# A change to a kernel

A Trainium2 kernel in Tile. Each change is traced through the code before it is run; then its result is given, and at the end why.

## The inputs

From the reference program:

~~~python
D_MODEL = 1024
BATCH = 1
SEQ = 512
DEPTH = 1
DEC_BATCH = 1
DEC_SEQ = 64
PAST_LEN = 256
CHUNK = 64
ML_HEADS = 4
ML_DHEAD = D_MODEL // ML_HEADS
ML_WIDTH = ML_HEADS * ML_DHEAD
CONV_W = 4
ATT_HEADS = 16
ATT_DHEAD = D_MODEL // ATT_HEADS
ATT_WIDTH = ATT_HEADS * ATT_DHEAD
BAND_CHUNKS = 8
MAX_REL = 128
D_FF = ((8 * D_MODEL) // 3 + 127) // 128 * 128
ALPHA = (2.0 * DEPTH) ** 0.25
BETA = (8.0 * DEPTH) ** -0.25
LN_EPS = 1e-5
NEG_INF = -1e30
SEG_SIZES = (ML_WIDTH,) * 4 + (ML_HEADS,) * 2 + (ATT_WIDTH,) * 3 + (D_MODEL,) * 2
SPLIT_IDX = [int(s) for s in np.cumsum(SEG_SIZES)[:-1]]
IN_WIDTH = int(sum(SEG_SIZES))
kernel_name = 'hybrid_streaming_mlstm_bandattn_step'
~~~

The reference program's inputs, by name, type and shape:

~~~text
x_prompt: float32 [1, 512, 1024]
x_sample: float32 [1, 64, 1024]
state_ml_conv: float32 [1, 1, 3, 2048]
state_ml_C: float32 [1, 1, 4, 256, 256]
state_ml_n: float32 [1, 1, 4, 256]
state_ml_m: float32 [1, 1, 4]
cache_att_k: float32 [1, 1, 256, 16, 64]
cache_att_v: float32 [1, 1, 256, 16, 64]
w_in: float32 [1, 1024, 9224]
b_ml_i: float32 [1, 4]
b_ml_f: float32 [1, 4]
ml_conv_w: float32 [1, 4, 2048]
ml_conv_b: float32 [1, 2048]
ml_norm_g: float32 [1, 1024]
att_rel_bias: float32 [1, 16, 257]
w_ml_proj: float32 [1, 1024, 1024]
w_att_proj: float32 [1, 1024, 1024]
w_out: float32 [1, 1024, 1024]
ffn1_w_gu: float32 [1, 1024, 5632]
ffn1_w_down: float32 [1, 2816, 1024]
ffn2_w_gu: float32 [1, 1024, 5632]
ffn2_w_down: float32 [1, 2816, 1024]
ln1_g: float32 [1, 1024]
ln1_b: float32 [1, 1024]
ln2_g: float32 [1, 1024]
ln2_b: float32 [1, 1024]
ln3_g: float32 [1, 1024]
ln3_b: float32 [1, 1024]
~~~

## The kernel

This version passes the check below. Parts that the changes do not touch are left out, as marked.

~~~python
import heapq
from collections import deque
from contextlib import ExitStack
import concourse.bass as bass
import concourse.tile as tile
from concourse import mybir
from concourse.masks import make_identity
from concourse._compat import with_exitstack
F32 = mybir.dt.float32
F32R = mybir.dt.float32r
I32 = mybir.dt.int32
AF = mybir.ActivationFunctionType
ALU = mybir.AluOpType
PSUM = bass.MemoryType.PSUM
P = 128
NP_ = 512
NS = 64
T = NP_ + NS
D = 1024
KT = D // P
FF = 2816
FT = FF // P
HALVES_ = ((0, 256), (256, 320)), ((0, 320), (320, 256))
BLOCK2, BLOCK3 = (0, 128), (0, 128, 192)
BLOCKS_ = (BLOCK2, BLOCK3), (BLOCK3, BLOCK2)
NPAST = 256
ALPHA = 2.0 ** 0.25
EPS = 1e-5
NEG = -1e30
C_LN = 0
# ... lines 31 to 35 left out
class Order:
    def __init__(self):
        self.now = 0.0
        self.heap = []
        self.seq = 0
        self.bg = deque()
        self.bg_t = 0.0
# ... lines 43 to 45 left out
    def pop(self):
        t, _, fn = heapq.heappop(self.heap)
        self.now = max(self.now, t)
        fn()
    def tick(self):
        while self.heap and self.heap[0][0] <= self.now:
            self.pop()
        while self.bg and self.bg_t <= self.now:
            self.bg_t = self.now + self.bg[0][0]
            if next(self.bg[0][1], self) is self:
                self.bg.popleft()
    def force(self, cond):
        while not cond():
            if self.heap:
                self.pop()
            elif next(self.bg[0][1], self) is self:
                self.bg.popleft()
    def drain(self):
        while self.heap:
            self.pop()
@with_exitstack
def tile_layer(ctx: ExitStack, tc: tile.TileContext, ins, outs):
    nc = tc.nc
    PE, ACT, DVE, POOL, SP = nc.tensor, nc.scalar, nc.vector, nc.gpsimd, nc.sync
    ctx.enter_context(tc.manual_schedule(engines={mybir.EngineType.PE}))
    od = Order()
    HALVES, BLOCKS = list(HALVES_[0]), list(BLOCKS_[0])
    later = od.later
    const = ctx.enter_context(tc.tile_pool(name="const", bufs=1))
    wpool = ctx.enter_context(tc.tile_pool(name="wpool", bufs=2))
    slots = ctx.enter_context(tc.tile_pool(name="slots", bufs=24))
    psum = ctx.enter_context(tc.tile_pool(name="psum", bufs=4, space=PSUM))
    uid = [0]
    def hot(off):
        def wrap(fn):
            def run(*a, **k):
                with tc.high_priority(offset=off):
                    return fn(*a, **k)
            return run
        return wrap
    def nm(s):
        uid[0] += 1
        return f"{s}_{uid[0]}"
    def slot(dt, pool=None, tag="s", **kw):
        return (pool or slots).tile([P, T], dt, tag=tag, name=nm(tag), **kw)
    def bank(tag="aux"):
        return psum.tile([P, 512], F32, tag=tag, name=nm(tag))
    def f(ap):
        return ap.bitcast(F32)
# ... lines 95 to 102 stand in the diff
        mm(ps, wh, xh, start, False)
        mm(ps, wh, xl, False, False)
        mm(ps, wl, xh, False, stop)
    def transpose(out, in_, idn):
        PE.transpose(out, in_, idn)
        od.now += 110
    def act(out, in_, func=AF.Copy, **kw):
        ACT.activation(out, in_, func, **kw)
    def tt(out, a, b, op, eng=None):
        return (eng or DVE).tensor_tensor(out, a, b, op=op)
    def stt(out, a, s, b, op0, op1):
        DVE.scalar_tensor_tensor(out=out, in0=a, scalar=s, in1=b, op0=op0, op1=op1)
    def ts(out, a, s1, s2, op0, op1=None, eng=None):
        kw = {} if op1 is None else {"op1": op1}
        (eng or DVE).tensor_scalar(out=out, in0=a, scalar1=s1, scalar2=s2, op0=op0, **kw)
    def pround(out, in_):
        ts(out, in_, 1.0, 0.0, ALU.mult, ALU.add, eng=POOL)
    NWB = 4
# ... lines 121 to 126 stand in the diff
    CPF = (4, 5, 6, 7)
# ... lines 128 to 134 stand in the diff
        while True:
            c = wst["conv"]
            if wst["dma"] < min(len(plan), c + 2):
                i = wst["dma"]
                raws[i] = wpool.tile([P, 1024], F32, tag="wr", name=nm("wr"), bufs=2)
                src = plan[i][1]
# ... lines 141 to 147 stand in the diff
                if plan[c][0] == "if":
                    r3 = raw[:, :n].rearrange("p (k c) -> p k c", c=64)
                    h3 = hi.rearrange("p (k c) -> p k c", c=P)
                    act(h3[:, :, 0:64], r3)
                    tt(h3[:, :, 64:128], r3, f(h3[:, :, 0:64]), ALU.subtract)
                    parts[c] = (hi, None)
                else:
                    lo = wpool.tile([P, 1024], F32R, tag="wl", name=nm("wl"), bufs=NWB)
                    step = n if plan[c][0] not in PIECES else 512
                    for a in range(0, n, step):
                        act(hi[:, a:a + step], raw[:, a:a + step])
                        tt(lo[:, a:a + step], raw[:, a:a + step], f(hi[:, a:a + step]), ALU.subtract,
                           POOL if plan[c][0] in ON_POOL else DVE)
                    parts[c] = (hi, lo)
                wst["conv"] += 1
                continue
            return
    def take(key):
        c = wst["taken"]
        assert plan[c][0] == key, (plan[c][0], key)
        wst["taken"] += 1
        if wst["conv"] <= c:
            pump(1)
        assert c in parts
        later(300, pump)
        return c
    def done(c):
        del parts[c]
        wst["done"] += 1
        later(50, pump)
    NORMAL = (((0,), (0,)), ((0,), (1,)))
# ... lines 179 to 183 left out
    class Act:
        def __init__(self, parts_=None):
            self.p = parts_ or []
            self.ready = None
        def get(self, k, hf):
            if self.ready is not None:
                od.force(lambda: (k, hf) in self.ready)
            return self.p[k]
    def gemm(tiles, xs, cbs, passes=NORMAL, tags=None):
        ids = {}
        pss = {}
        last = {}
        for p, (tl, _) in enumerate(passes):
            for t in tl:
                last[t] = p
        for p, (tl, hl) in enumerate(passes):
            nch = len(tiles[tl[0]])
            k0 = 0
            for c in range(nch):
                for t in tl:
                    if (t, c) not in ids:
                        ids[t, c] = take(tiles[t][c][0])
                nk = tiles[tl[0]][c][1]
                for i in range(nk):
                    k = k0 + i
                    ww = slice(i * P, (i + 1) * P)
                    st, sp = k == 0, c == nch - 1 and i == nk - 1
                    for t in tl:
                        wh, wl = parts[ids[t, c]]
                        for hf in hl:
                            if (t, hf) not in pss:
                                pss[t, hf] = bank(tags[t] if tags else "mm")
                            xh, xl = xs.get(k, hf)
                            o = pss[t, hf][:, :HALVES[hf][1]]
                            mm(o, wh[:, ww], hs(xh, hf), st, False)
                            mm(o, wh[:, ww], hs(xl, hf), False, sp and wl is None)
                            if wl is not None:
                                mm(o, wl[:, ww], hs(xh, hf), False, sp)
                            od.tick()
                for t in tl:
                    if last[t] == p:
                        done(ids[t, c])
                k0 += nk
            for t in tl:
                for hf in hl:
                    cbs[t](hf, pss[t, hf][:, :HALVES[hf][1]])
    def one(key):
# ... lines 231 to 240 stand in the diff
    def plan_in(cols_):
        for c in cols_:
            plan.append((("in", c), w_in[c]))
    plan_ffn(1)
    plan_in((48, 40, 32))
    plan.append(("if", ins["w_if"]))
    for j in range(1, KT):
        plan_in((48 + j, 40 + j, 32 + j))
    plan_in(range(64, 72))
    plan += [(("ap", j), ins["w_ap"][j]) for j in range(KT)]
    for h in range(4):
        plan_in((8 + 2 * h, 9 + 2 * h, 2 * h, 2 * h + 1, 24 + 2 * h, 25 + 2 * h, 16 + 2 * h, 17 + 2 * h))
    plan_in(range(56, 64))
# ... lines 254 to 270 stand in the diff
        load_x(0, k0)
        SP.dma_start(w0[:, 1, ww], ins["w_gu1"][FT, :, ww])
    for k0 in range(0, KT, 2):
        load_x(1, k0)
    cols = const.tile([P, NCOL], F32, name="cols")
    SP.dma_start(cols, ins["cols"])
    one_ = const.tile([P, P], F32, name="one")
    POOL.memset(one_, 1.0)
    ident = const.tile([P, P], F32, name="ident")
    make_identity(nc, ident)
    ones_r = const.tile([P, P], F32R, name="ones_r")
    act(ones_r, one_, scale=1.0 / P)
    mhalf = const.tile([P, 8], F32, name="mhalf")
    POOL.memset(mhalf, -0.5)
    ones_d = const.tile([P, P], F32, name="ones_d")
    POOL.memset(ones_d, 1.0 / D)
    onec = const.tile([P, 1], F32, name="onec")
    POOL.memset(onec, 1.0 / D)
    def ccol(i):
        return cols[:, i:i + 1]
    idle = bank()
    for _ in range(WARM):
# ... lines 293 to 300 stand in the diff
            hi, lo = parts[c]
            act(hi[:, ww], w0[:, c, ww])
            tt(lo[:, ww], w0[:, c, ww], f(hi)[:, ww], ALU.subtract)
            if c < 2:
                split_x(0, k0 + c)
    for k in range(KT):
        split_x(1, k)
    first.close()
    def rsqrt_cols(pool, v, n, tag):
# ... lines 310 to 317 stand in the diff
            self.d = {}
            self.d0 = None
            self.out = Act([None] * KT)
            self.out.ready = set()
            self.prepared = set()
        def cb(self, j):
            return lambda hf, ps: self.collect(j, hf, ps)
        def half(self, j, hf):
            if j not in self.d:
                self.d[j] = slot(F32)
            return hs(self.d[j], hf)
        def residual(self, j, hf):
            dh = self.half(j, hf)
            xh, xl = self.xs.p[j]
            stt(dh, hs(f(xh), hf), self.scale, hs(self.c0, hf), ALU.mult, ALU.subtract)
            stt(dh, hs(f(xl), hf), self.scale, dh, ALU.mult, ALU.add)
            self.prepared.add((j, hf))
        def collect(self, j, hf, ps):
            dh = self.half(j, hf)
            if j == 0:
                xh, xl = self.xs.p[j]
                stt(dh, hs(f(xh), hf), self.scale, ps, ALU.mult, ALU.add)
                stt(dh, hs(f(xl), hf), self.scale, dh, ALU.mult, ALU.add)
                self.prepared.add((j, hf))
                later(2380, lambda: self.shift(hf, dh))
            else:
                od.force(lambda: (j, hf) in self.prepared)
                with tc.high_priority(offset=HOT):
                    tt(dh, ps, dh, ALU.add)
                    self.moments(j, hf, dh)
                if j < KT - 1:
                    self.residual(j + 1, hf)
        def shift(self, hf, dh):
            if self.d0 is None:
                self.d0 = slot(F32R)
            n = HALVES[hf][1]
            cp = bank()
            dr = hs(self.d0, hf)
            act(dr, dh)
            mm(cp[:, :n], ones_r, dr, True, True)
            act(hs(self.c0, hf), cp[:, :n])
            tt(dh, dh, hs(self.c0, hf), ALU.subtract)
            act(hs(self.s1, hf), dh)
            act(hs(self.s2, hf), dh, AF.Square)
            self.residual(1, hf)
        def moments(self, j, hf, dh):
            s1, s2 = hs(self.s1, hf), hs(self.s2, hf)
            sq = self.lp.tile([P, 320], F32, tag="sq", name=nm("sq"), bufs=2)[:, :HALVES[hf][1]]
            act(sq, dh, AF.Square)
            tt(s1, s1, dh, ALU.add)
            tt(s2, s2, sq, ALU.add)
            if j == KT - 1:
                later(L_STATS, lambda: self.stats(hf))
        def sums(self, hf, st, q, s):
            for i, t0 in enumerate(BLOCKS[hf]):
                c = 3 * q + i
                mm(st[:, c:c + 1], s[:, t0:t0 + P], onec, True, True)
        def stats(self, hf):
            lp = self.lp
            s1, s2 = hs(self.s1, hf), hs(self.s2, hf)
            n, nb = HALVES[hf][1], len(BLOCKS[hf])
            st, bc = bank(), bank()[:, :n]
            self.sums(hf, st, 0, s1)
            mm(bc, ones_d, s1, True, True)
            self.sums(hf, st, 1, s2)
            with tc.high_priority(offset=HOT):
                var = lp.tile([P, 3], F32, tag="var", name=nm("var"), bufs=2)[:, :nb]
                m2 = lp.tile([P, 3], F32, tag="m2", name=nm("m2"), bufs=2)[:, :nb]
                act(m2, st[:, 0:nb], AF.Square)
                stt(var, st[:, 3:3 + nb], self.eps, m2, ALU.add, ALU.subtract)
                rs, power = rsqrt_cols(lp, var, nb, f"rs{hf}")
                dg = lp.tile([P, 320], F32, tag="sq", name=nm("dg"), bufs=2)[:, :n]
                tt(dg[:, 0:2 * P].rearrange("p (b c) -> p b c", c=P), ident.unsqueeze(1).to_broadcast([P, 2, P]),
                   rs[:, 0:2].unsqueeze(2).to_broadcast([P, 2, P]), ALU.mult)
                if nb == 3:
                    ts(dg[:, 2 * P:], ident[:, 64:], rs[:, 2:3], None, ALU.mult)
            later(L_MEAN, lambda: self.centre(hf, bc, power))
            later(L_SPREAD, lambda: self.spread(hf, dg))
        def centre(self, hf, bc, power):
            mb = hs(self.c0, hf)
            act(mb, bc)
            with tc.issue_after(power.ins):
                for j in range(KT):
                    dh = hs(self.d[j], hf)
                    tt(dh, dh, mb, ALU.subtract, POOL if j in (CPF if self.final is not None and hf else CP) else DVE)
        def spread(self, hf, dg):
            rb = bank()[:, :HALVES[hf][1]]
            mm(rb, one_, dg, True, True)
            for j in range(KT):
                later(860 * j, lambda j=j: self.apply(j, hf, rb))
        def apply(self, j, hf, rb):
            if (j, 1) not in self.prepared:
                later(300, lambda: self.apply(j, hf, rb))
                return
            t0, n = HALVES[hf]
            dh = hs(self.d[j], hf)
            g = ccol(C_LN + self.gi * 16 + j)
            b_ = ccol(C_LN + self.gi * 16 + 8 + j)
            stt(dh, dh, g, rb, ALU.mult, ALU.mult)
            if self.final is None:
# ... lines 418 to 425 stand in the diff
                SP.dma_start(self.final[:, j, t0:t0 + n], dh)
            else:
                if j % 2 == 0:
                    self.pair = slot(F32)[:, :2 * n].rearrange("p (a c) -> p a c", a=2)
                act(self.pair[:, j % 2, :], dh, AF.Identity, bias=b_)
                if j % 2:
                    SP.dma_start(self.final[:, j - 1:j + 1, t0:t0 + n], self.pair)
        def close(self):
            if self.final is None:
                od.force(lambda: len(self.out.ready) == 2 * KT)
# ... lines 436 to 480 stand in the diff
    mr = gp.tile([64, T + 66], F32R, name="mr")
    sel = gp.tile([64, 4], F32R, name="sel")
    scol = gp.tile([4, 8], F32, name="scol")
    tcol = gp.tile([P, 5, 12], F32, name="tcol")
    tstack = ExitStack()
    tp = tstack.enter_context(tc.tile_pool(name="gtmp", bufs=1, side="right", reuse_waits="tile"))
    rows = tp.tile([P, T], F32, name="rows")
    mw = tp.tile([64, T + 66], F32, name="mw")
    mrow, wd = mw[0:4, 0:T], mw[0:4, T:]
    li, fx, t2, t3 = (tp.tile([4, T], F32, name=s) for s in ("li", "fx", "t2", "t3"))
    t1 = rows[0:4, :]
    z4 = gp.tile([4, 1], F32, name="z4")
    SP.dma_start(scol[:, 0:4], ins["gcol"])
    POOL.memset(z4, 0.0)
    POOL.memset(rows, 0.0)
    POOL.memset(mw, 0.0)
    tt(sel, ident[0:64, 0:4], ident[0:64, 32:36], ALU.add)
    POOL.memset(tcol[:, 4, :], 1.0)
    gdone, behind = [], []
    vf0, kf0, qf0 = (slot(F32, tp, t) for t in ("vf0", "kf0", "qf0"))
    def gate_cb(hf, ps):
        for dst, tmp, p0, bc in ((li, t1, 0, 0), (fx, t2, 32, 1)):
            act(hs(dst, hf), ps[p0:p0 + 4])
            act(hs(tmp, hf), ps[64 + p0:64 + p0 + 4])
            stt(hs(dst, hf), hs(dst, hf), scol[:, bc:bc + 1], hs(tmp, hf), ALU.add, ALU.add)
    def gate_rows():
        with tc.issue_after(behind[-1].ins):
            stt(t1, fx, -1.0, fx, ALU.mult, ALU.max)
        yield None
        yield act(t1, t1, AF.Exp, scale=-1.0)
        yield ts(t2, t1, 2.0, None, ALU.add)
        for a in range(0, T, 144):
            yield DVE.reciprocal(t2[:, a:a + 144], t2[:, a:a + 144])
        yield tt(t1, t1, t2, ALU.mult)
        yield tt(t2, t1, t1, ALU.mult)
        yield ts(t3, t2, 1.0 / 15, None, ALU.mult)
        for c in (13, 11, 9, 7, 5, 3):
            yield stt(t3, t3, 1.0 / c, t2, ALU.add, ALU.mult)
        yield stt(t3, t3, 1.0, t1, ALU.add, ALU.mult)
        yield ts(t3, t3, 2.0, None, ALU.mult)
        yield stt(t3, fx, 0.0, t3, ALU.min, ALU.subtract)
        bcum, arow, mt = t2, t1, t3
        for a, b in ((0, NP_), (NP_, T)):
            yield DVE.tensor_tensor_scan(out=bcum[:, a:b], data0=z4.to_broadcast([4, b - a]), data1=t3[:, a:b], initial=0.0,
                                         op0=ALU.add, op1=ALU.add)
        yield tt(arow, li, bcum, ALU.subtract)
        yield DVE.tensor_tensor_scan(out=mrow[:, :NP_], data0=z4.to_broadcast([4, NP_]), data1=arow[:, :NP_], initial=0.0,
                                     op0=ALU.add, op1=ALU.max)
        yield DVE.tensor_tensor_scan(out=mrow[:, NP_:], data0=z4.to_broadcast([4, NS]), data1=arow[:, NP_:],
                                     initial=scol[:, 2:3], op0=ALU.add, op1=ALU.max)
        yield tt(mt, bcum, mrow, ALU.add)
        SP.dma_start(outs["m"][:, 0:1], mt[:, NP_ - 1:NP_])
        SP.dma_start(outs["m"][:, 1:2], mt[:, T - 1:T])
        for i, (a, b) in enumerate(((0, NP_), (NP_, T))):
            ts(scol[:, 4 + i:5 + i], mrow[:, b - 1:b], -1.0, None, ALU.mult)
            yield act(rows[32:36, a:b], arow[:, a:b], AF.Exp, bias=scol[:, 4 + i:5 + i])
        yield act(rows[64:68, :], mt, AF.Exp, scale=-1.0)
        yield act(wd[:, 0:64], mrow[:, NP_:], AF.Exp, bias=scol[:, 2:3], scale=-1.0)
        yield act(wd[:, 64:65], mrow[:, T - 1:T], AF.Exp, bias=scol[:, 2:3], scale=-1.0)
        yield act(mr, mw)
        yield tt(mr[32:36, :], mw[0:4, :], f(mr[0:4, :]), ALU.subtract)
        for _ in range(6):
            yield None
        for b in range(5):
            w = min(P, T - b * P)
# ... lines 546 to 558 left out
    def out_cb(t, key, j):
        def cb(hf, ps):
            act(hs(t, hf), ps)
            if hf == 1:
                SP.dma_start(outs[key][:, j, :], t)
        return cb
    def att_qkv(j):
        ap_ = apool[0]
        st = {}
        def bias():
# ... lines 569 to 585 left out
        def v_tr():
            for b0, nb in ((0, 4), (4, 1)):
# ... lines 588 to 593 left out
                hi = vc[:w, b0:b0 + nb, :, 0:64].rearrange("p b e c -> p (b e) c")
                lo = vc[:w, b0:b0 + nb, :, 64:128].rearrange("p b e c -> p (b e) c")
# ... lines 596 to 637 left out
    def att_core(j, st):
# ... lines 639 to 643 left out
        def softmax(sc, mx, w, then):
# ... lines 645 to 647 left out
            def scale():
# ... lines 649 to 681 left out
        def values(e):
# ... lines 683 to 687 left out
            tmp = ap_.tile([P, 512], F32, tag="sc", name=nm("tmp"), bufs=6)[0:64, :]
# ... lines 689 to 732 left out
    opool.append(ostack.enter_context(tc.tile_pool(name="op", bufs=8, reuse_waits="tile")))
    apool[0] = astack.enter_context(tc.tile_pool(name="att", bufs=1, reuse_waits="tile"))
# ... lines 735 to 740 left out
    for j in range(KT):
# ... lines 742 to 744 left out
        if j == 3:
            od.drain()
            astack.close()
            ospool = tc.tile_pool(name="os", bufs=16, reuse_waits="tile")
# ... lines 749 to 751 left out
            def os_split():
                for o_ in OT:
                    hi, lo = slot(F32R, osp, "os"), slot(F32R, osp, "os")
# ... lines 755 to 772 left out
    hp = hstack.enter_context(tc.tile_pool(name="hp", bufs=8, reuse_waits="tile"))
    HF = []
    mstack = ExitStack()
    mp = mstack.enter_context(tc.tile_pool(name="ml", bufs=1, reuse_waits="tile"))
# ... lines 777 to 790 left out
    def conv_start(ct):
        R = mp.tile([P, LR], F32, tag="R", name=nm("R"))
        def cb(hf, ps):
            if hf == 0:
                POOL.memset(R[:, 0:3], 0.0)
                POOL.tensor_copy(R[:, 515:518], cols[:, C_HIST + 3 * ct:C_HIST + 3 * ct + 3])
                act(R[:, 3:259], ps)
            else:
                act(R[:, 259:515], ps[:, :256])
                act(R[:, 518:582], ps[:, 256:320])
                POOL.tensor_copy(conv_st[:, ct, 0:3], R[:, 512:515])
                POOL.tensor_copy(conv_st[:, ct, 3:6], R[:, 579:582])
        return R, cb
    def conv_rest(R, ct, scale, tail=None):
# ... lines 805 to 811 left out
        hi, lo = slot(F32R, mp, "qk", bufs=8), slot(F32R, mp, "qk", bufs=8)
# ... lines 813 to 830 left out
    def ml_qkov(h, early):
# ... lines 832 to 835 left out
        for e in range(2):
            ct = 8 + 2 * h + e
            R, cb = conv_start(ct)
            gemm(one(("in", ct)), H, [cb])
            kf, hi, lo = conv_rest(R, ct, 1.0 / 16)
            st["k"].append((hi, lo))
            ce = slice(e * P, (e + 1) * P)
            def k_sink(b0, nb, w, v4, ce=ce):
                for b in range(nb):
                    ws = tcol[:w, b0 + b, 4 + h:5 + h]
# ... lines 846 to 849 left out
        for e in range(2):
            ct = 2 * h + e
            R, cb = conv_start(ct)
            gemm(one(("in", ct)), H, [cb])
            _, hi, lo = conv_rest(R, ct, 1.0, qtail[:, e, :])
# ... lines 855 to 923 left out
    def ml_late(h, st):
        W, (ch, cl), (kwh, kwl), wdb, qs_ = st["W"], st["C"], st["kw"], st["wdb"], st["qs"]
        hf_ = mp.tile([P, 5, 258], F32, tag="hf", name=nm("hf"))
        mv = mp.tile([P, 5, 2], F32, tag="mv", name=nm("mv"))
        dn = mp.tile([P, 5, 2], F32, tag="dn", name=nm("dn"))
# ... lines 929 to 959 left out
        def norm():
# ... lines 961 to 969 left out
            rs, _ = rsqrt_cols(mp, var, 5, "mrs")
# ... lines 971 to 976 left out
        def back(e):
# ... lines 978 to 983 left out
            tt(og[:, :NP_], pt, og[:, :NP_], ALU.mult)
            tt(og[:, NP_:], pt2[:, :NS], og[:, NP_:], ALU.mult)
            HF.append(og)
# ... lines 987 to 1001 left out
    mg = Act()
    sg = {}
    pend = []
    for j in range(2):
        gemm(one(("in", 56 + j)), H, [lambda hf, ps, j=j: pend.append((j, hf, ps))])
    od.drain()
    SP.dma_start(outs["conv"], conv_st)
    mstack.close()
    rstack = ExitStack()
    mgp = rstack.enter_context(tc.tile_pool(name="mg", bufs=16, side="right", reuse_waits="tile"))
    hts = ExitStack()
    htp = hts.enter_context(tc.tile_pool(name="ht", bufs=16, side="right", reuse_waits="tile"))
    gmp = hts.enter_context(tc.tile_pool(name="gm", bufs=8, reuse_waits="tile"))
    for j in range(2):
        sg[j] = slot(F32, gmp, "sg")
    for j, hf, ps in pend:
        act(hs(sg[j], hf), ps, AF.Sigmoid)
    HT = Act()
    def ht_split():
        for o in HF:
            hi, lo = slot(F32R, htp, "H"), slot(F32R, htp, "H")
            act(hi, o)
            yield tt(lo, o, f(hi), ALU.subtract)
            HT.p.append((hi, lo))
    od.bg.append((1300, ht_split()))
    for j in range(2, KT):
        s = sg[j] = slot(F32, gmp, "sg")
        gemm(one(("in", 56 + j)), H, [lambda hf, ps, s=s: act(hs(s, hf), ps, AF.Sigmoid)])
    od.force(lambda: len(HT.p) == KT)
    def mp_cb(j):
        def cb(hf, ps):
            s, m = hs(sg[j], hf), hs(matt[j], hf)
            tt(s, s, ps, ALU.mult)
            tt(m, m, s, ALU.add, POOL)
            if len(mg.p) <= j:
                mg.p.append((slot(F32R, mgp, "mg"), slot(F32R, mgp, "mg")))
            hi, lo = mg.p[j]
            act(hs(hi, hf), m)
            tt(hs(lo, hf), m, hs(f(hi), hf), ALU.subtract)
        return cb
    for j in range(KT):
        gemm(one(("mp", j)), HT, [mp_cb(j)])
# ... lines 1044 to 1056 stand in the diff
def kernel(**inputs):
    import numpy as np
    import concourse.bacc as bacc
    from concourse.bass_utils import run_bass_kernel_spmd
    a = {k: np.asarray(v) for k, v in inputs.items()}
    def wtiles(w):
        k, n = w.shape
        return np.ascontiguousarray(w.reshape(k // P, P, n // P, P).transpose(2, 1, 0, 3)).reshape(n // P, P, k)
    def colvec(v):
        return v.reshape(-1, P).T
    x = np.concatenate([a["x_prompt"][0], a["x_sample"][0]], axis=0)
    w_in = a["w_in"][0]
    w_if = np.zeros((P, KT, 64), np.float32)
    w_if[:, :, 0:4] = w_in[:, 4096:4100].reshape(KT, P, 4).transpose(1, 0, 2)
    w_if[:, :, 32:36] = w_in[:, 4100:4104].reshape(KT, P, 4).transpose(1, 0, 2)
    cols = np.zeros((P, NCOL), np.float32)
    for i in range(3):
        cols[:, C_LN + 16 * i:C_LN + 16 * i + 8] = colvec(a[f"ln{i + 1}_g"][0])
        cols[:, C_LN + 16 * i + 8:C_LN + 16 * i + 16] = colvec(a[f"ln{i + 1}_b"][0])
# ... lines 1076 to 1088 left out
    arrays = {
        "xT": np.ascontiguousarray(x.T.reshape(KT, P, T).transpose(1, 0, 2)),
# ... lines 1091 to 1097 left out
        "w_if": w_if.reshape(P, KT * 64),
# ... lines 1099 to 1102 left out
        "kpastT": np.ascontiguousarray(
            a["cache_att_k"][0, 0].reshape(NPAST, D).T.reshape(KT, P, NPAST).transpose(1, 0, 2)),
# ... lines 1105 to 1108 left out
    feed, ins = {}, {}
    for k, v in arrays.items():
        feed[f"in_{k}"] = v
        ins[k] = nc.dram_tensor(f"in_{k}", v.shape, mybir.dt.from_np(v.dtype), kind="ExternalInput").ap()
    outs = {k: nc.dram_tensor(f"out_{k}", s, F32, kind="ExternalOutput").ap() for k, s in _OUTS}
    with tile.TileContext(nc) as tc:
        tile_layer(tc, ins, outs)
    r = run_bass_kernel_spmd(nc, [feed], core_ids=[0]).results[0]
    o = {k: np.asarray(r[f"out_{k}"]) for k, _ in _OUTS}
    def tokens(z):
        return z.transpose(2, 1, 0).reshape(T, D)
    y, kk, vv = tokens(o["y"]), tokens(o["k"]), tokens(o["v"])
    conv = o["conv"].transpose(2, 1, 0).reshape(2, 3, 2 * D)
# ... lines 1122 to 1131 left out
~~~

## The check

Each version is built for the chip and then run in the instruction-level simulator with its race detector on. The run must end, and the outputs must be finite and agree with the reference within bounds. A version can fail by a data race, a semaphore race, a deadlock, NaN or inf, wrong values, a read of memory that it has not written, or a refusal by the build. The simulator fills memory that was never written with NaN and refuses most reads of bytes that still belong to an earlier tile. Tile gives a tile its slot at its first write; tiles of one tag take their slots in the order in which the code first writes them, while other ready work may be reordered; a deadlock over slots is found when the kernel is built.

## Change 1, to the kernel above

~~~diff
--- before.py
+++ after.py
@@ -95,8 +95,8 @@
     def hs(t, hf):
         t0, n = HALVES[hf]
         return t[:, t0:t0 + n]
-    def mm(out, lhsT, rhs, start, stop):
-        PE.matmul(out, lhsT, rhs, start=start, stop=stop)
+    def mm(out, lhsT, rhs, start, stop, **kw):
+        PE.matmul(out, lhsT, rhs, start=start, stop=stop, **kw)
         n, m = rhs.free_size(), lhsT.free_size()
         od.now += max(n / 2.4, m * 0.83) + 2 if lhsT.dtype == F32R else max(n / 0.6, m * 1.7)
     def mm3(ps, wh, wl, xh, xl, start, stop):
@@ -121,6 +121,8 @@
     HOT = 300
     WARM = 8
     LAST = {1: 6, 2: 6}
+    CL = {1: 2, 2: 3}
+    NX = 10
     PIECES = {("gu2", 0, 0), ("gu2", 0, 1), ("gu2", 1, 0), ("gu2", 1, 1), ("in", 48), ("in", 40), ("in", 32)}
     ON_POOL = {("gu2", 0, 0), ("gu2", 1, 0)}
     CP = (6, 7)
@@ -128,7 +130,7 @@
     GR = 450
     L_MEAN, L_STATS, L_SPREAD = 300, 1440, 4920
     plan = []
-    wst = {"dma": 0, "conv": 0, "taken": 0, "done": 0, "pool": False}
+    wst = {"dma": 0, "conv": 0, "taken": 0, "done": 0, "stop": 0}
     raws, parts = {}, {}
     @hot(30)
     def pump(limit=2):
@@ -141,7 +143,7 @@
                 SP.dma_start(raws[i][:, :src.shape[1]], src)
                 wst["dma"] += 1
                 continue
-            if c < len(plan) and c < wst["taken"] + limit and c < wst["done"] + NWB:
+            if c < wst["stop"] and c < wst["taken"] + limit and c < wst["done"] + NWB:
                 raw = raws.pop(c)
                 n = plan[c][1].shape[1]
                 hi = wpool.tile([P, 1024], F32R, tag="wh", name=nm("wh"), bufs=NWB)
@@ -231,10 +233,12 @@
         return [[(key, KT)]]
     w_in = ins["w_in"]
     DC = ((0, 8), (8, 8), (16, 6))
+    stops = []
     def plan_ffn(n):
-        for j in range(FT):
+        for j in range(CL[n]):
             for e in range(2):
                 plan.append(((f"gu{n}", j, e), ins[f"w_gu{n}"][e * FT + j]))
+        stops.append(len(plan))
         for j in (*range(KT), *range(LAST[n], KT)):
             for c, (k0, nk) in enumerate(DC):
                 plan.append(((f"dn{n}", j, c), ins[f"w_dn{n}"][j][:, k0 * P:(k0 + nk) * P]))
@@ -254,17 +258,20 @@
     plan += [(("mp", j), ins["w_mp"][j]) for j in range(KT)]
     plan += [(("o", j), ins["w_o"][j]) for j in range(KT)]
     plan_ffn(2)
+    stops.append(len(plan))
+    wst["stop"] = stops[0]
     X = Act([(slot(F32R), slot(F32R)) for _ in range(KT)])
     first = ExitStack()
     fpool = first.enter_context(tc.tile_pool(name="first", bufs=1, side="right", reuse_waits="tile"))
     w0 = fpool.tile([P, 3, 1024], F32, name="w0")
-    xr = [fpool.tile([P, KT, n], F32, name=f"xr{hf}") for hf, (_, n) in enumerate(HALVES)]
+    xr = [slot(F32) for _ in range(KT)]
     for c in range(3):
         parts[c] = tuple(wpool.tile([P, 1024], F32R, tag=t, name=nm(t), bufs=NWB) for t in ("wh", "wl"))
     wst["dma"] = wst["conv"] = 3
     def load_x(hf, k0):
         t0, n = HALVES[hf]
-        SP.dma_start(xr[hf][:, k0:k0 + 2, :], ins["xT"][:, k0:k0 + 2, t0:t0 + n])
+        for k in (k0, k0 + 1):
+            SP.dma_start(xr[k][:, t0:t0 + n], ins["xT"][:, k, t0:t0 + n])
     for k0 in range(0, KT, 2):
         ww = slice(k0 * P, (k0 + 2) * P)
         SP.dma_start(w0[:, 0:3:2, ww], ins["w_gu1"][0:2, :, ww].rearrange("c p n -> p c n"))
@@ -293,8 +300,8 @@
         PE.matmul(idle[:, 0:P], one_, one_, start=True, stop=True)
     def split_x(hf, k):
         hi, lo = X.p[k]
-        act(hs(hi, hf), xr[hf][:, k, :])
-        tt(hs(lo, hf), xr[hf][:, k, :], hs(f(hi), hf), ALU.subtract)
+        act(hs(hi, hf), hs(xr[k], hf))
+        tt(hs(lo, hf), hs(xr[k], hf), hs(f(hi), hf), ALU.subtract)
     for k0 in range(0, KT, 2):
         ww = slice(k0 * P, (k0 + 2) * P)
         for c in (0, 1, 2):
@@ -310,8 +317,8 @@
         y = pool.tile([P, n], F32, tag=tag, name=nm(tag))
         return y, POOL.tensor_tensor(y, v, mhalf[:, :n], op=ALU.pow)
     class Norm:
-        def __init__(self, xs, scale, eps, gi, final=None):
-            self.xs, self.scale, self.eps, self.gi, self.final = xs, scale, eps, gi, final
+        def __init__(self, xs, scale, eps, gi, final=None, keep=False):
+            self.xs, self.scale, self.eps, self.gi, self.final, self.keep = xs, scale, eps, gi, final, keep
             self.stack = ExitStack()
             lp = self.lp = self.stack.enter_context(tc.tile_pool(name=nm("ln"), bufs=1, reuse_waits="tile"))
             self.c0, self.s1, self.s2 = slot(F32, lp, "c0"), slot(F32, lp, "s1"), slot(F32, lp, "s2")
@@ -418,8 +425,13 @@
                 if self.out.p[j] is None:
                     self.out.p[j] = (slot(F32R), slot(F32R))
                 hi, lo = self.out.p[j]
-                act(hs(hi, hf), dh, AF.Identity, bias=b_)
-                stt(hs(lo, hf), dh, b_, hs(f(hi), hf), ALU.add, ALU.subtract)
+                if self.keep:
+                    act(dh, dh, AF.Identity, bias=b_)
+                    act(hs(hi, hf), dh)
+                    tt(hs(lo, hf), dh, hs(f(hi), hf), ALU.subtract)
+                else:
+                    act(hs(hi, hf), dh, AF.Identity, bias=b_)
+                    stt(hs(lo, hf), dh, b_, hs(f(hi), hf), ALU.add, ALU.subtract)
                 self.out.ready.add((j, hf))
             elif hf == 0:
                 act(dh, dh, AF.Identity, bias=b_)
@@ -436,45 +448,215 @@
             else:
                 od.drain()
             self.stack.close()
-    def ffn(xs, n, gi, final=None, prev=None):
-        hh = Act()
-        wave = {}
-        with tc.tile_pool(name=nm("ff"), bufs=2 * FT, side="right", reuse_waits="tile") as fp:
-            gts = {}
+    HT_ = T // 2
+    class Combos:
+        def __init__(self, xs, raw, pool):
+            self.xs, self.raw, self.pool, self.n = xs, raw, pool, 0
+            self.b = {}
+        def tile(self):
+            self.n += 1
+            return slot(F32R, self.pool, "tx", bufs=NX) if self.n <= NX else slot(F32R)
+        def make(self, i):
+            k1, k2 = 4 + i, i
+            r1, r2 = self.raw[k1], self.raw[k2]
+            a, b = slice(0, HT_), slice(HT_, T)
+            (h1, l1), (h2, l2) = self.xs.p[k1], self.xs.p[k2]
+            d = self.b[i] = {"b11": (h1[:, a], l1[:, a]), "b21": (h2[:, a], l2[:, a]), "b22": (h2[:, b], l2[:, b])}
+            tmp = self.pool.tile([P, 2, HT_], F32, tag="tt", name=nm("tt"), bufs=1)
+            u, v = tmp[:, 0, :], tmp[:, 1, :]
+            def out(key, src, sign, hi, lo):
+                act(hi, src, scale=sign)
+                if sign > 0:
+                    tt(lo, src, f(hi), ALU.subtract)
+                else:
+                    stt(lo, src, sign, f(hi), ALU.mult, ALU.subtract)
+                d[key] = (hi, lo)
+            ha, la = self.tile(), self.tile()
+            tt(u, r1[:, b], r1[:, a], ALU.subtract)
+            tt(v, r2[:, b], r1[:, b], ALU.subtract)
+            out("t1", u, -1.0, ha[:, a], la[:, a])
+            out("t3", v, 1.0, ha[:, b], la[:, b])
+            hb, lb = self.tile(), self.tile()
+            tmp = self.pool.tile([P, 2, HT_], F32, tag="tt", name=nm("tt"), bufs=1)
+            u2, v2 = tmp[:, 0, :], tmp[:, 1, :]
+            tt(u2, r2[:, b], u, ALU.subtract)
+            tt(v2, u2, r2[:, a], ALU.subtract)
+            out("t2", u2, -1.0, hb[:, a], lb[:, a])
+            out("t4", v2, 1.0, hb[:, b], lb[:, b])
+    class Units:
+        def __init__(self, n, j0, hr, pool, combos):
+            self.w, self.hr, self.pool, self.x = ins[f"w_gu{n}"], hr, pool, combos
+            self.raw, self.ws, self.p = {}, {}, {}
+            self.js = list(range(j0, FT))
+        def load(self, j):
+            if j >= FT:
+                return
+            w = self.raw[j] = self.pool.tile([P, 2048], F32, tag="wu", name=nm("wu"), bufs=2)
+            SP.dma_start(w[:, 0:1024], self.w[j])
+            SP.dma_start(w[:, 1024:2048], self.w[FT + j])
+        def parts(self, src, small=False):
+            n = 512 if small else 1024
+            if small:
+                hi, lo = (self.pool.tile([P, 512], F32R, tag=t, name=nm(t), bufs=1) for t in ("ah", "al"))
+            else:
+                hi, lo = (wpool.tile([P, 1024], F32R, tag=t, name=nm(t), bufs=NWB) for t in ("wh", "wl"))
+            act(hi, src)
+            tt(lo, src, f(hi), ALU.subtract)
+            return [(hi[:, a:a + 512], lo[:, a:a + 512]) for a in range(0, n, 512)]
+        @hot(30)
+        def prep(self, j, what):
+            if j >= FT:
+                return
+            w, p = self.raw[j], self.p.setdefault(j, {})
+            if what == "a":
+                p["a12"], p["a11"] = self.parts(w[:, 0:1024])
+            elif what == "s":
+                q = self.pool.tile([P, 2, 512], F32, tag="ws", name=nm("ws"), bufs=1)
+                r = self.pool.tile([P, 2, 512], F32, tag="wt", name=nm("wt"), bufs=1)
+                tt(q, w[:, 512:1536].rearrange("p (a c) -> p a c", c=512),
+                   w[:, 1536:2048].unsqueeze(1).to_broadcast([P, 2, 512]), ALU.add)
+                tt(r[:, 0, :], q[:, 1, :], w[:, 512:1024], ALU.add)
+                tt(r[:, 1, :], r[:, 0, :], w[:, 0:512], ALU.add)
+                self.ws[j] = q, r
+            elif what == "t":
+                p["s2"], p["s4"] = self.parts(self.ws[j][1].rearrange("p a c -> p (a c)"))
+            elif what == "u":
+                p["s3"], p["s1"] = self.parts(self.ws.pop(j)[0].rearrange("p a c -> p (a c)"))
+            else:
+                (p["a22"],) = self.parts(w[:, 1024:1536], True)
+                del self.raw[j]
+        def product(self, ps, j, wk, xk, start, last):
+            wh, wl = self.p[j].pop(wk)
+            for i in range(4):
+                ww = slice(i * P, (i + 1) * P)
+                xh, xl = self.x.b[i][xk]
+                for a, b, lst in ((wh, xh, False), (wh, xl, False), (wl, xh, i == 3)):
+                    mm(ps, a[:, ww], b, start and i == 0 and a is wh and b is xh, lst and last,
+                       skip_group_check=True)
+                od.tick()
+        def copy(self, ps, tag, bufs):
+            e = self.pool.tile([P, HT_], F32, tag=tag, name=nm(tag), bufs=bufs)
+            act(e, ps)
+            return e
+        def run(self, tail):
+            cur = None
+            for j in self.js + [None]:
+                new = None
+                if j is not None:
+                    new = dict(j=j, X=bank("mm")[:, :HT_], h=self.hr.tile([P, T], F32, tag="h", name=nm("h"), bufs=FT))
+                    self.product(new["X"], j, "a11", "b11", True, False)
+                    with tc.high_priority(offset=60):
+                        new["E1"] = self.copy(new["X"], "e1", 1)
+                if cur is not None:
+                    self.finish(cur, j, tail)
+                if j is None:
+                    return
+                h = new["h"]
+                Y = bank("mm")[:, :HT_]
+                self.product(Y, j, "a12", "b21", True, True)
+                with tc.high_priority(offset=60):
+                    tt(h[:, :HT_], Y, new["E1"], ALU.add)
+                    act(h[:, :HT_], h[:, :HT_], AF.Silu)
+                self.prep(j + 1, "a")
+                self.prep(j + 1, "s")
+                self.product(new["X"], j, "s2", "t2", False, False)
+                with tc.high_priority(offset=60):
+                    new["E2"] = self.copy(new["X"], "e2", 2)
+                self.prep(j + 1, "t")
+                Z = new["Z"] = bank("mm")[:, :HT_]
+                self.product(Z, j, "s1", "t1", True, False)
+                self.product(new["X"], j, "s3", "t3", False, False)
+                with tc.high_priority(offset=60):
+                    e3 = self.copy(new["X"], "e3", 1)
+                    c = new["c"] = self.pool.tile([P, HT_], F32, tag="c22", name=nm("c22"), bufs=2)
+                    stt(c, e3, -1.0, Z, ALU.mult, ALU.subtract)
+                self.prep(j + 1, "u")
+                cur = new
+        def finish(self, u, nxt, tail):
+            j, h = u["j"], u["h"]
+            self.product(u["X"], j, "a22", "t4", False, True)
+            with tc.high_priority(offset=60):
+                stt(h[:, :HT_], u["X"], -1.0, h[:, :HT_], ALU.mult, ALU.mult)
+            self.prep(j + 1, "b")
+            self.load(j + 3)
+            if nxt is None:
+                tail()
+            self.product(u["Z"], j, "s4", "b22", False, True)
+            with tc.high_priority(offset=60):
+                tt(h[:, HT_:], u["Z"], u["E2"], ALU.add)
+                act(h[:, HT_:], h[:, HT_:], AF.Silu)
+                tt(h[:, HT_:], h[:, HT_:], u["c"], ALU.mult)
+            self.hr_done(j, h)
+    class Hidden(Act):
+        def __init__(self, raw, pools):
+            super().__init__()
+            self.raw, self.pools = raw, pools
+        def upto(self, k):
+            while len(self.p) <= min(k, FT - 1):
+                j = len(self.p)
+                pool, tag = self.pools[j >= FT // 2]
+                hi, lo = (pool.tile([P, T], F32R, tag=tag, name=nm(tag), bufs=FT) for _ in range(2))
+                act(hi, self.raw[j])
+                tt(lo, self.raw[j], f(hi), ALU.subtract)
+                self.p.append((hi, lo))
+        def get(self, k, hf):
+            self.upto(k + 4)
+            return self.p[k]
+    def ffn(xs, n, gi, raw, final=None, prev=None):
+        hh = {}
+        with tc.tile_pool(name=nm("hr"), bufs=FT, side="right", reuse_waits="tile") as hr:
             def gate_cb(j):
                 def cb(hf, ps):
-                    gts[j, hf] = fp.tile([P, 320], F32, tag="gt", name=nm("gt"), bufs=2)[:, :HALVES[hf][1]]
-                    act(gts[j, hf], ps, AF.Silu)
+                    if j not in hh:
+                        hh[j] = hr.tile([P, T], F32, tag="h", name=nm("h"), bufs=FT)
+                    act(hs(hh[j], hf), ps, AF.Silu)
                 return cb
             def up_cb(j):
-                def cb(hf, ps):
-                    gt = gts[j, hf]
-                    if len(hh.p) <= j:
-                        hh.p.append((slot(F32R, fp, "h"), slot(F32R, fp, "h")))
-                    hi, lo = hh.p[j]
-                    tt(gt, gt, ps, ALU.mult)
-                    act(hs(hi, hf), gt)
-                    tt(hs(lo, hf), gt, hs(f(hi), hf), ALU.subtract)
-                return cb
+                return lambda hf, ps: tt(hs(hh[j], hf), hs(hh[j], hf), ps, ALU.mult)
             def key(j, e):
                 return [((f"gu{n}", j, e), KT)]
             if prev is None:
                 gemm([key(0, 0), key(0, 1), key(1, 0)], xs, [gate_cb(0), up_cb(0), gate_cb(1)], WAVE3,
                      ["mm", "mm", "aux"])
-                gemm([key(1, 1)], xs, [up_cb(1)])
             else:
                 gemm([key(0, 0), key(0, 1), key(1, 0), key(1, 1)], xs, [gate_cb(0), up_cb(0), gate_cb(1), up_cb(1)], WAVE4)
                 prev.close()
-            for j in range(2, FT):
-                gemm([key(j, 0)], xs, [gate_cb(j)])
-                gemm([key(j, 1)], xs, [up_cb(j)])
+            with tc.tile_pool(name=nm("sx"), bufs=1, side="right", reuse_waits="tile") as sx:
+                combos = Combos(xs, raw, sx)
+                un = Units(n, CL[n], hr, sx, combos)
+                un.hr_done = hh.__setitem__
+                j0 = CL[n]
+                un.load(j0)
+                un.load(j0 + 1)
+                combos.make(0)
+                un.prep(j0, "a")
+                rest = [(1, 1)] if prev is None else [(2, 0), (2, 1)]
+                for c, (j, e) in enumerate(rest):
+                    gemm([key(j, e)], xs, [up_cb(j) if e else gate_cb(j)])
+                    if c == 0:
+                        combos.make(1)
+                        combos.make(2)
+                        combos.make(3)
+                        un.prep(j0, "s")
+                        un.prep(j0, "t")
+                un.prep(j0, "u")
+                un.prep(j0, "b")
+                un.load(j0 + 2)
+                def tail():
+                    stops.pop(0)
+                    wst["stop"] = stops[0]
+                    pump(2)
+                un.run(tail)
             if final is not None:
                 HALVES[:], BLOCKS[:] = HALVES_[1], BLOCKS_[1]
-            ln = Norm(xs, 2.0 * ALPHA, 4.0 * EPS, gi, final)
-            for j, hl in [(j, (0, 1)) for j in range(LAST[n])] + [(j, (hf,)) for hf in (0, 1) for j in range(LAST[n], KT)]:
-                gemm([[((f"dn{n}", j, c), nk) for c, (_, nk) in enumerate(DC)]], hh, [ln.cb(j)], (((0,), hl),))
+            with tc.tile_pool(name=nm("hc"), bufs=FT, side="right", reuse_waits="tile") as hc:
+                hp_ = Hidden(hh, ((hc, "hc"), (hr, "h")))
+                hp_.upto(5)
+                ln = Norm(xs, 2.0 * ALPHA, 4.0 * EPS, gi, final)
+                for j, hl in [(j, (0, 1)) for j in range(LAST[n])] + [(j, (hf,)) for hf in (0, 1) for j in range(LAST[n], KT)]:
+                    gemm([[((f"dn{n}", j, c), nk) for c, (_, nk) in enumerate(DC)]], hp_, [ln.cb(j)], (((0,), hl),))
         return ln
-    ln1 = ffn(X, 1, 0)
+    ln1 = ffn(X, 1, 0, xr)
     H = ln1.out
     gstack = ExitStack()
     gp = gstack.enter_context(tc.tile_pool(name="gate", bufs=1, side="right", reuse_waits="tile"))
@@ -1044,13 +1226,13 @@
     hts.close()
     hstack.close()
     gate_close = gstack.close
-    ln2 = Norm(H, ALPHA, EPS, 1)
+    ln2 = Norm(H, ALPHA, EPS, 1, keep=True)
     for j in range(5):
         gemm(one(("o", j)), mg, [ln2.cb(j)])
     gemm([[(("o", j), KT)] for j in (5, 6, 7)], mg, [ln2.cb(j) for j in (5, 6, 7)], SKEW3, ["mm", "mm", "aux"])
     rstack.close()
     gate_close()
-    ln3 = ffn(ln2.out, 2, 2, outs["y"], ln2)
+    ln3 = ffn(ln2.out, 2, 2, ln2.d, outs["y"], ln2)
     ln3.close()
 _OUTS = (("y", (P, KT, T)), ("conv", (P, 16, 6)), ("pC", (4, P, 2, 258)), ("sC", (4, P, 2, 258)), ("m", (4, 2)),
          ("k", (P, KT, T)), ("v", (P, KT, T)))
~~~

### Trace

1. The diff, hunk by hunk:
- `mm` passes `**kw` through.
- `CL`, `NX = 10` and `wst["stop"]` are new, and `pump` converts only below the stop.
- `plan_ffn` plans gate/up weights only for `range(CL[n])` and records `stops`.
- `xr` moves from the `first` pool to eight `slot(F32)` tiles of tag "s". `load_x` and `split_x` follow.
- `Norm` gains `keep`, which writes the biased value back to `dh`.
- `ffn` gets `Combos`, `Units` and `Hidden`, with pools "hr" (22 buffers of tag "h"), "sx" and "hc" (22 buffers).
- The calls pass `xr` and `ln2.d` as raw inputs.

2. Shared slots of tag "s", bufs 24. X takes 16 and `xr` takes 8, which makes exactly 24. `make(0)` and `make(1)` draw 8 tiles from "tx". `make(2)` draws tiles 9 and 10 there, and 11 and 12 from `slots`. `xr[0]`, `xr[4]`, `xr[1]` and `xr[5]` have had their last reads by then. `make(3)` wants four more. The two still unused of those four, plus `xr[2]` and `xr[6]`, supply them. This closes. In the second layer `ln2.out` (16) and `ln2.d` (8) again make 24, once H has been read by `residual(7)`.

3. Is the seven-product algebra right? Take A11 = gate k4-7, A12 = gate k0-3, A21 = up k4-7, A22 = up k0-3, and B1 = x k4-7, B2 = x k0-3.
- `q` = (A11+A21, A22+A21). `r0` = A11+A21+A22 and `r1` = r0+A12.
- `t1` = B11-B12, `t3` = B22-B12, `t2` = -(B22-B12+B11), `t4` = B22-B12+B11-B21.
- With A' = -A for the up rows these are Winograd's sums. X after `s2*t2` is U2, and after `s3*t3` it is U3. Z = P5, so `c` = -(U3+P5) = up on the second half.
- X after `a22*t4` is minus up on the first half. `stt(h, X, -1.0, h, mult, mult)` restores the sign.
- Z after `s4*b22`, plus E2, is gate on the second half.
The values are right.

4. PSUM. In `product`, `start and i == 0 and a is wh and b is xh` is true for one matmul per X, Y or Z, so `first_mm` clears bits only at the opening. The Trainium skill's PSUM page allows a synchronised read of a partial sum in the middle of a group. The copies E1, E2 and e3 are such reads, and Tile orders the next PE write behind each one. Of the four "mm" banks, X, Y, Z and the next X fill them at the start of a trip. `finish` frees the old X and Z, and the next Y takes the bank of the old Y. This holds.

5. Weight slots `wh`/`wl`, NWB = 4. A unit uses tiles a, t and u. While unit j runs, a' and t' come in, with a free before t'. When u' is written, t(j) still holds s4, while s3 and s1 of u(j) have been issued. Live are t(j), a', t' and u', which is four. `load(j + 3)` follows `prep(j + 1, "b")`, whose `del self.raw[j]` marks the last use of one of the two "wu" tiles. `tail` advances `stops` before the down weights are taken, so `assert c in parts` can hold.

6. SBUF space. The old peak was slots 55296 + wpool 40960 + ff 101376 + gt 2560 + norm about 9.6 KB. The new unit phase is 55296 + 40960 + hr 50688 + sx. The sx pool is 23040+2304+16384+4096+4096+4096+1152+2304+1152+2304 = 60928, giving 207872. The old peak is about 209.8 KB beside the same const pool. The hr + hc phase is 101376 plus the norm without gt. Both are below the old peak, so space is not refused.

7. `Hidden` and its slots. `hh` holds 22 raw tiles: `hh[0]` and `hh[1]` (and `hh[2]` in the second layer) from `gate_cb`, the rest from `run`. All are `hr.tile([P, T], F32, tag="h", ..., bufs=FT)`. FT = 22, so "h" is full when the units end. `upto` picks `self.pools[j >= FT // 2]`:
- j = 0 to 10: hi and lo from `hc`, 11*2 = 22 tiles, which fills its 22 slots. Each step ends the life of `raw[j]`, so 11 slots of "h" come free.
- j = 11: "h" holds raw 11 to 21 (11). hi and lo make 13, and after `tt` raw[11] goes, leaving 12.
- Each further j adds one net. After j = 15: 16.
- j = 20: before it, 9*2 = 18 split tiles plus raw[20] and raw[21] make 20. hi and lo make 22, which just fits. After it: 21.
- j = 21: before it, 20 split tiles plus raw[21] make 21. `act(hi, self.raw[j])` takes the 22nd. `tt(lo, self.raw[j], f(hi), ALU.subtract)` is the first write of `lo` and needs a 23rd.

8. Can any slot come free before that `tt`? raw[21] cannot, because the same `tt` reads it and its release depends on all accessors. The split tiles of j = 11 to 20 cannot either. `get(k, hf)` calls `upto(k + 4)`, so j = 21 is reached at k = 17 of the first down gemm. The later gemms for output tiles 1 to 7 read every `self.p[k]` again, and PE is held to program order. The `hc` tiles are equally live and belong to another pool. The old pool had 2 * FT slots for the split tiles plus a separate "gt" for the raw value. The new pair has 44 slots for 44 split tiles plus one live raw tile, 45 in all.

9. Could an idle tile sit in the count, making it pessimistic? No other tile uses tag "h", and hi and lo are separate `tile` calls, neither written over raw. The count of 45 against 44 stands. It is the same in both layers and meets the first layer first.

10. Remaining places. With `keep`, `dh` is written, then read by `act` and `tt`, and `make` runs after `prev.close()`, which forces all 16 ready entries. `h[:, :HT_]` and `h[:, HT_:]` cover all 576 columns before `Hidden` reads them. No unwritten bytes appear there.

11. Weighing. The algebra, banks, weight slots and space all close. The last split in `Hidden.upto` needs a slot that only its own completion would free, on every schedule. The forecast is a slot deadlock in the first feed-forward layer, found when the kernel is built.

Verdict before the run: it deadlocks (chance of passing: 4 in 100).

### Result

The version deadlocked.

~~~text
DeadlockException: Deadlock detected!
Tile tt_54_401 (needed by I-402, InstTensorTensor from kernel.py::112) is waiting for a slot of tag 'tt' of pool 'sx_46' (bufs=1); all of that tag's slots are held by tt_49_390.
Tile wr_455_3017 (needed by I-3018, InstDMACopy from kernel.py::143) is waiting for a slot of tag 'wr' of pool 'wpool' (bufs=2); all of that tag's slots are held by wr_35_219, wr_38_225.
Tile ah_105_658 (needed by I-660, InstActivation from kernel.py::110) is waiting for a slot of tag 'ah' of pool 'sx_46' (bufs=1); all of that tag's slots are held by ah_83_531.
Tile wu_107_662 (needed by I-663, InstDMACopy from kernel.py::495) is waiting for a slot of tag 'wu' of pool 'sx_46' (bufs=2); all of that tag's slots are held by wu_48_387, wu_85_535.
Tile ws_111_699 (needed by I-701, InstTensorTensor from kernel.py::112) is waiting for a slot of tag 'ws' of pool 'sx_46' (bufs=1); all of that tag's slots are held by ws_92_573.
Tile wh_100_625 (needed by I-627, InstActivation from kernel.py::110) is waiting for a slot of tag 'wh' of pool 'wpool' (bufs=4); all of that tag's slots are held by wh_79_523, wh_81_527, wh_90_569, wh_95_592.
If the tiles on a line above must be live at the same time, raise bufs= for their tag or give some of them another tag.
  line 1296, in kernel: with tile.TileContext(nc) as tc:
~~~

## Trying a fix

The message's first line has `tt_54_401` waiting for the one slot of tag `tt`, held by `tt_49_390`. In `Combos.make` the second `tmp` is first written by `tt(u2, r2[:, b], u, ALU.subtract)`, which still reads `u` of the first `tmp`. With `bufs=1` that instruction waits for its own completion. The other lines are tiles queued behind it. As long as that instruction reads `u`, a repair needs a second slot or no second tile. After `out("t1", ...)` and `out("t3", ...)` neither `u` nor `v` is needed except as that operand, so both can be overwritten, which costs no space. The same slip stands in `Hidden.upto`: at j = 21 tag `h` holds 20 split tiles, raw[21] and `hi`, and `lo` is the 23rd (steps 7 to 9). It needs a 45th slot, given to `hc`.

~~~diff
--- before.py
+++ after.py
@@ -478,6 +478,5 @@
             out("t3", v, 1.0, ha[:, b], la[:, b])
             hb, lb = self.tile(), self.tile()
-            tmp = self.pool.tile([P, 2, HT_], F32, tag="tt", name=nm("tt"), bufs=1)
-            u2, v2 = tmp[:, 0, :], tmp[:, 1, :]
+            u2, v2 = u, v
             tt(u2, r2[:, b], u, ALU.subtract)
             tt(v2, u2, r2[:, a], ALU.subtract)
@@ -595,6 +594,6 @@
             while len(self.p) <= min(k, FT - 1):
                 j = len(self.p)
-                pool, tag = self.pools[j >= FT // 2]
-                hi, lo = (pool.tile([P, T], F32R, tag=tag, name=nm(tag), bufs=FT) for _ in range(2))
+                hi, lo = (pool.tile([P, T], F32R, tag=tag, name=nm(tag), bufs=nb)
+                          for pool, tag, nb in (self.pools[j >= FT // 2], self.pools[FT // 2 <= j < FT - 1]))
                 act(hi, self.raw[j])
                 tt(lo, self.raw[j], f(hi), ALU.subtract)
@@ -651,5 +650,5 @@
                 HALVES[:], BLOCKS[:] = HALVES_[1], BLOCKS_[1]
             with tc.tile_pool(name=nm("hc"), bufs=FT, side="right", reuse_waits="tile") as hc:
-                hp_ = Hidden(hh, ((hc, "hc"), (hr, "h")))
+                hp_ = Hidden(hh, ((hc, "hc", FT + 1), (hr, "h", FT)))
                 hp_.upto(5)
                 ln = Norm(xs, 2.0 * ALPHA, 4.0 * EPS, gi, final)
~~~

The in-place subtractions keep the values, and Tile orders them after the reads by `out`. `hc` now takes 23 tiles and `h` never exceeds 22, so both slot cycles close. The extra slot adds 2304 bytes to the down phase, 256 fewer than the 2560 of the removed `gt`, so it should still fit beside the norm. The weight, unit and PSUM tags count out within their slots. Left-out lines, the partial-sum reads and rounding in the seven-product form remain unproven by a run. Chance of passing: 80 in 100.

The patched version passed the check.

The run confirms that the patched version builds and agrees with the reference; it was not run on a chip. The patch cures the fault. It gives up an overlap: the new differences wait until `t1` and `t3` are split from `u` and `v`. `bufs=2` on both `tt` tiles would also break that slot cycle, but it adds 2304 bytes to the 207872 of step 6, which is a little above the old peak counted there. No run shows that it fits. No run tested the hunks on `Hidden` alone, so their need rests on the count.

## Why change 1 failed

A tile gets its slot at its first write, by the check's description, and keeps it until all its accessors have run, which is Tile's rule. An instruction that first writes one tile and reads another of the same tag therefore needs two slots. The same rule governs `tt(lo, self.raw[j], f(hi), ALU.subtract)`. Before the change no `Combos` existed, and split tiles had 2 * FT slots apart from "gt".

On a chip. The build stops while the instructions are being ordered, so no program exists and nothing reaches a chip.

The trace in hindsight. The outcome was reached by a wrong cause. Step 11 decided it, with "The last split in `Hidden.upto` needs a slot that only its own completion would free" as the deciding fault. The fault met first is the second "tt" tile in `make(0)`. Step 2 passed through `make` counting only "tx" and "s" tiles, and step 6 entered 2304 bytes for "tt" without asking how many live at once.

The count in steps 7 to 9 recomputes: 45 tiles against 44 slots in both pools. The message does not name tag "h", and no run tested that second fault alone. The patched version does not have it, since the 23rd slot of "hc" makes 45.

To carry over. When a change draws a tile of a tag whose slots may all be held, check that at least one of the holders can finish all its accesses before the instruction that first writes the new tile has run. With `bufs=1`, it is enough for a deadlock that this instruction, or one that must come after it, still reads the old tile. After finding one slot shortage, count every other new tag too, in the order in which the code first writes them.
